# A change to a kernel

A Trainium2 kernel in Tile. Each change is traced through the code before it is run; then its result is given, and at the end why.

## The inputs

From the reference program:

~~~python
D_MODEL = 1024
BATCH = 1
SEQ = 1024
DEPTH = 2
GRID_W = 64
CTX_LEN = 256
W_CONV = D_MODEL
W_LRU = D_MODEL
W_EVEN = W_CONV + W_LRU
N_LRU_HEADS = 8
LRU_HEAD_DIM = W_LRU // N_LRU_HEADS
CONV_WIDTH = 31
CONV_PAD = (15, 15)
SHORT_CONV_WIDTH = 4
SHORT_CONV_PAD = (2, 1)
LRU_C = 8.0
W_POOL = 2 * D_MODEL
POOL_WINDOWS = (2, 4, 8, 16)
N_POOL_GROUPS = len(POOL_WINDOWS)
POOL_GROUP_DIM = W_POOL // N_POOL_GROUPS
N_EVEN = (DEPTH + 1) // 2
N_ODD = DEPTH // 2
RMS_EPS = 1e-6
LN_EPS = 1e-5
kernel_name = "hybrid_conv_rglru_pool_prefix_dit"
_drawn_inputs = setup_inputs
def setup_inputs(seed: int = 0) -> dict:
    key = jax.random.key(seed)
    ks = jax.random.split(key, 32)
    f32 = jnp.float32
    def nrm(k, shape, s):
        return s * jax.random.normal(k, shape, f32)
    ua = jax.random.uniform(ks[20], (N_EVEN, 2, W_LRU), f32, 0.9, 0.999)
    pa = ua ** (1.0 / LRU_C)
    lam = jnp.log(pa) - jnp.log1p(-pa)
    return {
        "x": nrm(ks[0], (BATCH, SEQ, D_MODEL), 1.0),
        "c": nrm(ks[1], (BATCH, D_MODEL), 1.0),
        "ctx": nrm(ks[2], (BATCH, CTX_LEN, D_MODEL), 1.0),
        "c_ctx": nrm(ks[3], (D_MODEL,), 1.0),
        "norm_g": 1.0 + nrm(ks[4], (DEPTH, D_MODEL), 0.1),
        "mod_w": nrm(ks[5], (DEPTH, D_MODEL, 3 * D_MODEL), 0.5 * D_MODEL ** -0.5),
        "mod_b": nrm(ks[6], (DEPTH, 3 * D_MODEL), 0.02),
        "ev_w_in": nrm(ks[7], (N_EVEN, D_MODEL, 3 * W_CONV + 2 * W_LRU), D_MODEL ** -0.5),
        "ev_conv_w": nrm(ks[8], (N_EVEN, CONV_WIDTH, W_CONV), CONV_WIDTH ** -0.5),
        "ev_conv_b": nrm(ks[9], (N_EVEN, W_CONV), 0.02),
        "ev_ln_g": 1.0 + nrm(ks[10], (N_EVEN, W_CONV), 0.1),
        "ev_ln_b": nrm(ks[11], (N_EVEN, W_CONV), 0.02),
        "ev_sconv_w": nrm(ks[12], (N_EVEN, SHORT_CONV_WIDTH, W_LRU), SHORT_CONV_WIDTH ** -0.5),
        "ev_sconv_b": nrm(ks[13], (N_EVEN, W_LRU), 0.02),
        "ev_w_r": nrm(ks[14], (N_EVEN, 2, N_LRU_HEADS, LRU_HEAD_DIM, LRU_HEAD_DIM), LRU_HEAD_DIM ** -0.5),
        "ev_b_r": nrm(ks[15], (N_EVEN, 2, W_LRU), 0.02),
        "ev_w_i": nrm(ks[16], (N_EVEN, 2, N_LRU_HEADS, LRU_HEAD_DIM, LRU_HEAD_DIM), LRU_HEAD_DIM ** -0.5),
        "ev_b_i": nrm(ks[17], (N_EVEN, 2, W_LRU), 0.02),
        "ev_lam": lam,
        "ev_w_out": nrm(ks[18], (N_EVEN, W_EVEN, D_MODEL), W_EVEN ** -0.5),
        "od_w_in": nrm(ks[21], (N_ODD, D_MODEL, 2 * W_POOL), D_MODEL ** -0.5),
        "od_w_grp": nrm(ks[22], (N_ODD, N_POOL_GROUPS, POOL_GROUP_DIM, POOL_GROUP_DIM), POOL_GROUP_DIM ** -0.5),
        "od_scale": 1.0 + nrm(ks[23], (N_ODD, W_POOL), 0.1),
        "od_w_out": nrm(ks[24], (N_ODD, W_POOL, D_MODEL), W_POOL ** -0.5),
        "final_g": 1.0 + nrm(ks[25], (D_MODEL,), 0.1),
    }
def setup_inputs(seed=0):
    import zlib
    import numpy as np
    out = dict(_drawn_inputs(seed))
    spreads = {}
    factors = {'ctx': 9.584,
     'ev_conv_b': 8.0,
     'ev_ln_g': 6.256,
     'ev_ln_b': 32.485,
     'ev_b_r': 51.438,
     'ev_b_i': 25.016,
     'od_scale': 3.492}
    for name, (base, spread) in spreads.items():
        noise = np.random.default_rng([zlib.crc32(name.encode()), seed]).standard_normal(out[name].shape)
        drawn = base * np.exp(spread * noise) if base else spread * noise
        out[name] = __import__('jax').numpy.asarray(drawn.astype(out[name].dtype))
    for name, factor in factors.items():
        out[name] = (out[name] * factor).astype(out[name].dtype)
    return out
~~~

## The kernel

This version passes the check below. Parts that the changes do not touch are left out, as marked.

~~~python
from contextlib import ExitStack
import numpy as np
import concourse.bass as bass
import concourse.tile as tile
from concourse import mybir
from concourse._compat import with_exitstack
F32 = mybir.dt.float32
F32R = mybir.dt.float32r
AF = mybir.ActivationFunctionType
ALU = mybir.AluOpType
PSUM = bass.MemoryType.PSUM
P = 128
S = 1024
C = 256
E = C + S
D = 1024
KT = D // P
# ... lines 18 to 44 left out
def body(ctx, tc, xT, ctxT, cc, ccol, modT, modW, win, gw, wout, wu, grp, wg, wo1, small, edge, ident, outT):
# ... lines 46 to 61 left out
    def xtile(name, dt=F32):
        return xpool.tile([P, S], dt, tag="x", name=name)
# ... lines 64 to 84 left out
    def load(out, src):
        with ExitStack() as lctx:
            if chain[0] is not None:
                lctx.enter_context(tc.issue_after(chain[0].ins))
            d = nc.sync.dma_start(out, src)
            if chain[0] is not None:
                chain[0] = d
    def wload(src, name, eng, n=D, out=None):
        raw = wpool.tile([P, n], F32, tag="wr", name=f"wr_{name}")
        load(raw, src)
# ... lines 95 to 111 left out
        for _ in mm3_steps(ps, w, xs, cols, ks):
# ... lines 113 to 157 left out
    def rstd_cols(acc, name, idD, rpool, wn, marks=None):
        n = acc.shape[-1]
        nt = n // P
        ps, root = banks(f"ms_{name}", wn)
        r = rpool.tile([P, H // P], F32, tag=f"rc_{name}", name=f"rc_{name}")[:, :nt]
        for c in range(nt):
            nc.tensor.matmul(ps[:, c : c + 1], acc[:, c * P : (c + 1) * P], ones[:, 0:1], start=True, stop=True)
        root_done = nc.scalar.activation(r, ps[:, :nt], AF.Sqrt, bias=eps_r)
        if marks is not None:
            marks.append(root_done)
        nc.vector.reciprocal(r, r)
        t = ttile(f"dg_{name}")[:, :n]
        nc.vector.tensor_tensor(out=t.rearrange("p (c t) -> p c t", t=P),
                                in0=idD.unsqueeze(1).to_broadcast([P, nt, P]),
                                in1=r.unsqueeze(2).to_broadcast([P, nt, P]), op=mult)
        nc.tensor.matmul(root[:, :n], ones, t, start=True, stop=True)
        return root[:, :n]
    m0 = base.tile([P, 2, 3 * KT], F32, name="m0")
    a0 = base.tile([P, 2, KT], F32, name="a0")
    m1 = base.tile([P, 1, 3 * KT], F32, name="m1")
    a1 = base.tile([P, 1, KT], F32, name="a1")
    def mod_tile(t, l, m, raw, vecs, junk):
        for i, vec in enumerate(vecs):
            nc.vector.scalar_tensor_tensor(out=junk, in0=raw, scalar=1.0, in1=vec,
                                           op0=mult, op1=mult, accum_out=t[:, i, m : m + 1])
        n = len(vecs)
        v = t[:, :n, m]
        nc.vector.tensor_tensor(out=v, in0=v, in1=col(O_MB + l * 3 * KT + m).to_broadcast([P, n]), op=add)
    def mod_scale(t, a, l, k):
        n = t.shape[1]
        nc.vector.scalar_tensor_tensor(out=a[:, :, k], in0=t[:, :, KT + k], scalar=1.0,
                                       in1=col(O_NG + l * KT + k).to_broadcast([P, n]), op0=add, op1=mult)
    def load_c(i, t, part=slice(0, D)):
        nc.sync.dma_start(t, cc[i, part].partition_broadcast(P))
        nc.scalar.activation(t, t, AF.Silu)
    def fold(g, raw_tile, out_tile, g_tile, w_tile, kps):
        gh, gl = [], []
        raws = []
        for i in range(2):
            raws.append(raw_tile(f"graw_{g}_{i}"))
            load(raws[i], grp[g, i])
        yield
        for i, raw in enumerate(raws):
            th = g_tile(f"gh_{g}_{i}", F32R)
            tl = g_tile(f"gl_{g}_{i}", F32R)
            if g == 3:
                split_small(raw, th, tl)
            else:
                split(raw, th, tl, nc.vector)
            gh += [th[:, 0:H], th[:, H:D]]
            gl += [tl[:, 0:H], tl[:, H:D]]
        yield
        ws = []
        for n, kp in enumerate(kps):
            raw = wr_tile(f"wr_wu_{g}_{kp}")
            load(raw, wu[g, kp])
            ws.append([w_tile[n](f"w{c}_wu_{g}_{kp}", F32R) for c in "hl"])
            split_small(raw, *ws[n])
        yield
        for kp, (wh, wl) in zip(kps, ws):
            for s in range(2):
                ps = psum(f"fold_{g}_{kp}_{s}")
                for i in range(4):
                    kc = slice(i * 2 * P + s * P, i * 2 * P + (s + 1) * P)
                    for w, x in ((wh, gh), (wh, gl), (wl, gh)):
                        on("pe", nc.tensor.matmul, ps, w[:, kc], x[i], start=(i == 0 and w is wh and x is gh),
                           stop=(i == 3 and w is wl))
                        if (s, i, w) != (1, 3, wl):
                            yield
                dst = wfold[g][:, :, 2 * kp : 2 * kp + 2, :]
                o = out_tile(f"fo_{g}_{kp}_{s}")
                nc.scalar.copy(o, ps)
                nc.scalar.dma_start(dst[:, :, s, :].rearrange("m p c -> p m c"),
                                    o.rearrange("p (m c) -> p m c", c=P))
            yield
    def wr_tile(name):
        return wpool.tile([P, D], F32, tag="wr", name=name)
    fo_kept, fold_end, between = [], [None], []
    KP = KT // 2
    def fold_store():
# ... lines 238 to 243 stand in the diff
            raw = (whole_tile if g < 2 else xtile)(f"graw_{g}_{i}")
            load(raw, grp[g, i])
            if g:
                th, tl = g_tile(i)
                split_small(raw, th, tl)
                for t, l in ((th, gh), (tl, gl)):
                    l += [t[:, h] for h in HALF]
            else:
                gs += [raw[:, h] for h in HALF]
                if i == 0:
                    w0 = wpool.tile([P, D], F32, tag="wr", name="wu_0_0")
                    load(w0, wu[0, 0])
            if g == 1:
                yield
        if g != 1:
            yield
        for kp in kps:
            if g == 0:
                w = w0 if kp == 0 else wpool.tile([P, D], F32, tag=("wh", "wl", "wr")[kp - 1], name=f"wu_{g}_{kp}")
                if kp:
# ... lines 264 to 271 stand in the diff
            yield
            ps = [psum(f"fold_{g}_{kp}_{s}") for s in range(2)]
            n = len(parts)
            def part(s, p):
                for i in range(4):
                    kc = slice(i * 2 * P + s * P, i * 2 * P + (s + 1) * P)
                    with ExitStack() as octx:
                        if g == 1 and fold_end[0] is not None:
                            octx.enter_context(tc.issue_after(fold_end[0].ins))
                        mm = nc.tensor.matmul(ps[s], parts[p][0][:, kc], parts[p][1][i], start=(p + i == 0),
                                              stop=(p == n - 1 and i == 3))
                    if g == 1:
                        fold_end[0] = mm
            def result(s):
                dst = wfold[g][:, :, 2 * kp : 2 * kp + 2, :]
# ... lines 287 to 296 stand in the diff
                    if between:
                        between.pop(0)()
                result(s)
                if s == 0 and (g, kp) == (0, KP - 1):
                    yield
            yield
    EVAC = 1000
    cpool = tc.alloc_tile_pool(name="cpool", bufs=1)
    cth = [cpool.tile([P, D], F32R, name=f"cth{i}") for i in range(2)]
    ctl = [cpool.tile([P, D], F32R, name=f"ctl{i}") for i in range(2)]
    cL = cpool.tile([P, D], F32, name="cL")
    hh, hl, ch, cl = [], [], [], []
    with ExitStack() as sctx:
        fpool = sctx.enter_context(tc.tile_pool(name="fpool", bufs=8))
        gpool = sctx.enter_context(tc.tile_pool(name="gpool", bufs=4))
        spool = sctx.enter_context(tc.tile_pool(name="spool", bufs=1))
        sp = sctx.enter_context(tc.tile_pool(name="sp", bufs=1, space=PSUM))
        def fo_tile(name):
            return fpool.tile([P, H], F32, tag="fo", name=name)
        def g_tile(name):
            return gpool.tile([P, D], F32R, tag="g", name=name)
        def g_pair(g):
            return lambda i: (cth[i], ctl[i]) if g == 1 else [g_tile(f"g{n}_{g}_{i}") for n in "hl"]
        def whole_tile(name):
            return gpool.tile([P, D], F32, tag="g", name=name)
        folds = (u for g in range(3) for u in fold_early(g, EARLY[g], fo_tile, g_pair(g), whole_tile))
        def fold_some(n):
            for _ in range(n):
                next(folds, None)
        cps = [sp.tile([P, D], F32, name=f"c_{i}") for i in range(2)]
        cx = [spool.tile([P, D], F32, name=f"cx_{i}") for i in range(2)]
        xs = []
        acc = [atile("ssq0"), atile("ssq1")]
        ssq = psum("ssq")
        accc = spool.tile([P, C], F32, name="ssqc")
        def sumsq(acc_, v, n, first, name, eng):
            if first:
                nc.scalar.activation(acc_[:, :n], v, AF.Square)
            else:
                q = ttile(name)
                nc.scalar.activation(q[:, :n], v, AF.Square)
                eng.tensor_tensor(out=acc_[:, :n], in0=acc_[:, :n], in1=q[:, :n], op=add)
        junk = spool.tile([P, D], F32, name="junk")
        mraw = {}
        def load_mod(m):
            mraw[m] = dtile(f"mod0_{m}")
            load(mraw[m], modT[0, m])
        def factor(k, bias):
            nc.scalar.activation(a0[:, :, k], m0[:, :, KT + k], AF.Identity, scale=col(O_NG + k), bias=bias)
        small_steps = []
        def dots(m, held=False):
            raw = mraw.pop(m)
            for i in range(2):
                nc.vector.scalar_tensor_tensor(out=junk, in0=raw, scalar=1.0, in1=cps[i], op0=mult, op1=mult,
                                               accum_out=m0[:, i, m : m + 1])
            def step():
                with tc.high_priority(offset=EVAC):
                    if m < KT:
                        nc.scalar.activation(m0[:, :, m], m0[:, :, m], AF.Identity, bias=col(O_MB + m))
                    else:
                        factor(m - KT, mbng[:, m - KT : m - KT + 1])
            if held:
                small_steps.append(step)
            else:
                step()
        def modulation(k):
            for m in (k, KT + k):
                load_mod(m)
            for m in (k, KT + k):
                dots(m)
        idx = spool.tile([P, P], F32, name="idx")
        ccv = spool.tile([P, KT, 2], F32, name="ccv")
        rows_raw = {}
        def load_rows(j):
            for q in range(KT // KW):
                rows_raw[j, q] = dtile(f"modw_{j}_{q}")
                load(rows_raw[j, q][:, : KW * KR * P], modW[j, q])
        def mod_rows():
            whole = psum("modr")
            fold_end[0] = spread[0]
# ... lines 377 to 403 left out
        def modulate(k):
            t = xs[k]
            shift = m0[:, 0, k : k + 1]
            for h in range(2):
                nc.vector.scalar_tensor_tensor(out=t[:, HALF[h]], in0=t[:, HALF[h]], scalar=a0[:, 0, k : k + 1],
                                               in1=rx[h], op0=mult, op1=mult)
            th, tl = dtile(f"h0h_{k}", F32R), dtile(f"h0l_{k}", F32R)
            with tc.high_priority(offset=EVAC):
                high_[0] = nc.scalar.activation(th, t, AF.Identity, bias=shift)
            nc.vector.scalar_tensor_tensor(out=tl, in0=t, scalar=shift, in1=th.bitcast(F32), op0=add, op1=sub)
            hh.append(th)
            hl.append(tl)
        squared = [None] * 2
        def x_load(k):
            t = xtile(f"x_{k}")
            load(t, xT[k])
            xs.append(t)
# ... lines 421 to 447 left out
        def ctx_load(i):
            load(cx[i].rearrange("p (k n) -> p k n", n=C), ctxT[4 * i : 4 * i + 4].rearrange("k p n -> p k n"))
            if i == 0:
                csum.append(psum("csum"))
# ... lines 452 to 458 left out
                        nc.scalar.activation(q, v, AF.Square)
                        nc.vector.tensor_tensor(out=csum[0][:, :C] if i + q4 < 4 else accc, in0=csum[0][:, :C], in1=q, op=add)
        csum = []
        def ctx_scale():
            ps, rt = csum[0][:, C : 2 * C], ttile("sq_c")[:, :C]
            nc.tensor.matmul(ps, ones, accc, start=True, stop=True)
            nc.scalar.activation(rt, ps, AF.Sqrt, bias=eps_r)
            nc.vector.reciprocal(accc, rt)
            for k in range(KT):
                i, q4 = k // 4, k % 4
                cs = slice(q4 * C, (q4 + 1) * C)
                v, th, tl = [t[:, cs] for t in (cx[i], cth[i], ctl[i])]
                shift = m0[:, 1, k : k + 1]
                nc.vector.scalar_tensor_tensor(out=v, in0=v, scalar=a0[:, 1, k : k + 1], in1=accc, op0=mult, op1=mult)
                nc.scalar.activation(th, v, AF.Identity, bias=shift)
                nc.vector.scalar_tensor_tensor(out=tl, in0=v, scalar=shift, in1=th.bitcast(F32), op0=add, op1=sub)
                ch.append(th)
                cl.append(tl)
        def x_cols(h):
            n = H // P
            ps = psum(f"ms_x{h}")
            r = spool.tile([P, n], F32, name=f"rc_x{h}")
            for c in range(n):
                squared[1] = nc.tensor.matmul(ps[:, c : c + 1], acc[h][:, c * P : (c + 1) * P], ones[:, 0:1], start=True, stop=True)
            nc.scalar.activation(r, ps[:, :n], AF.Sqrt, bias=eps_r)
            nc.vector.reciprocal(r, r)
            t = ttile(f"dg_x{h}")
            nc.vector.tensor_tensor(out=t.rearrange("p (c t) -> p c t", t=P),
                                    in0=idx.unsqueeze(1).to_broadcast([P, n, P]),
                                    in1=r.unsqueeze(2).to_broadcast([P, n, P]), op=mult)
            return ps, t
        def x_spread(ps, t):
            spread[0] = nc.tensor.matmul(ps, ones, t, start=True, stop=True)
            return ps
        spread = [None]
        mbng = spool.tile([P, KD], F32, name="mbng")
        fold_some(1)
        load_mod(0)
        fold_some(2)
        load(sm[:, NL:], small[:, NL:])
        with tc.high_priority(offset=EVAC):
            decay_rates()
            nc.vector.scalar_tensor_tensor(out=mbng, in0=col(O_MB + KT, KD), scalar=1.0, in1=col(O_NG, KD),
                                           op0=add, op1=mult)
        dots(0, True)
        load_mod(KT)
        dots(KT, True)
        x_load(0)
        fold_some(2)
        x_load(1)
        load_mod(1)
        dots(1, True)
        x_load(2)
        load_mod(KT + 1)
        dots(KT + 1, True)
        x_load(3)
        fold_some(2)
        x_load(4)
        load_mod(2)
        dots(2, True)
        x_load(5)
        x_load(6)
        fold_some(2)
        x_load(7)
        load(ccv, ccol)
        nc.scalar.activation(ccv, ccv, AF.Silu)
        load(idx, ident)
        load_mod(KT + 2)
        dots(KT + 2, True)
        with tc.issue_after(squared[0].ins):
            nc.scalar.activation(a1[:, 0, 0:1], eps_l, AF.Sqrt)
            for step in small_steps:
                step()
        with tc.high_priority(offset=EVAC):
            rx = [x_cols(h) for h in range(2)]
        with tc.issue_after(squared[1].ins):
            fold_some(1)
        load_mod(3)
        dots(3)
        fold_some(1)
# ... lines 539 to 565 stand in the diff
        modulate(6)
        modulate(7)
        fold_some(1)
        fold_some(1)
        wxb = wload(win[3 * KT], "xb0", nc.gpsimd)
        ctx_load(0)
# ... lines 572 to 580 stand in the diff
    pc = ctx.enter_context(tc.tile_pool(name="pc", bufs=1, space=PSUM, reuse_waits="tile"))
    last = {}
    def on(eng, f, *args, **kw):
        with ExitStack() as octx:
            if eng in last:
                octx.enter_context(tc.issue_after(last[eng].ins))
            last[eng] = f(*args, **kw)
        return last[eng]
    def act(*args, **kw):
        return on("act", nc.scalar.activation, *args, **kw)
    def cast(dst, src):
        return on("act", nc.scalar.copy, dst, src)
    def gp(*args, **kw):
        return on("pool", nc.gpsimd.tensor_tensor, *args, **kw)
    def mm3_fixed(ps, w, xs, cols):
        hi, lo = w
        xh, xl = xs
        for k in range(KT):
            kc = slice(k * P, (k + 1) * P)
            on("pe", nc.tensor.matmul, ps, hi[:, kc], xh[k][:, cols], start=(k == 0), stop=False)
            on("pe", nc.tensor.matmul, ps, hi[:, kc], xl[k][:, cols], start=False, stop=False)
            on("pe", nc.tensor.matmul, ps, lo[:, kc], xh[k][:, cols], start=False, stop=(k == KT - 1))
            yield
    def all_of(steps):
        for _ in steps:
            pass
    def raw_load(src, name):
        raw = wpool.tile([P, D], F32, tag="wr", name=f"wr_{name}")
        nc.sync.dma_start(raw, src)
        return raw
    def raw_split(raw, name):
        hi = wpool.tile([P, D], F32R, tag="wh", name=f"wh_{name}")
        lo = wpool.tile([P, D], F32R, tag="wl", name=f"wl_{name}")
        cast(hi, raw)
        gp(out=lo, in0=raw, in1=hi.bitcast(F32), op=sub)
        return hi, lo
    us = []
    NT = 15
    wsum = base.tile([P, KT, NT], F32, name="wsum")
    taps = col(O_CONVW, KT * 31).rearrange("p (j k) -> p j k", k=31)
    nc.vector.tensor_tensor(out=wsum, in0=taps[:, :, 0 : 2 * NT : 2], in1=taps[:, :, 1 : 2 * NT : 2], op=add)
    edges = base.tile([P, KT], F32, name="edges")
    edge_junk = base.tile([P, 8], F32, name="edge_junk")
    lnacc = [atile("lnsum0"), atile("lnsum1")]
    fixed = [True]
    def vec(f, **kw):
        return on("vec", f, **kw) if fixed[0] else f(**kw)
    def tap(acc_, src, w, o, dst=None):
        a, b = max(0, -o), H - max(0, o)
        vec(nc.vector.scalar_tensor_tensor, out=(acc_ if dst is None else dst)[:, a:b], in0=src[:, a + o : b + o],
            scalar=w, in1=acc_[:, a:b], op0=mult, op1=add)
        if dst is not None:
            vec(nc.vector.tensor_copy, out=dst[:, b:], in_=acc_[:, b:])
    def conv(j):
        acc_, late = banks(f"conv{j}", 0)
        ue, uo = us[j][:, 0::2], us[j][:, 1::2]
        ub = uo if j >= NSPREAD else both_sum(j)
        bias, edge_ = col(O_CONVB + j), edges[:, j : j + 1]
        w = lambda k: col(O_CONVW + 31 * j + k)
        both = lambda n: wsum[:, j, n : n + 1] if n < NT else w(30)
        vec(nc.vector.tensor_scalar, out=acc_, in0=ue, scalar1=w(15), scalar2=None, op0=mult)
        yield
        vec(nc.vector.tensor_scalar, out=late, in0=uo, scalar1=w(16), scalar2=None, op0=mult)
        yield
        for n in range(NT + 1):
            if n < NT - 1 and n != 7:
                tap(acc_, ue, w(2 * n + 1), n - 7)
                yield
            if n != 8:
                tap(late, uo, w(2 * n), n - 8)
                yield
        if ub is uo:
            edge_sum(j)
            vec(nc.vector.tensor_tensor, out=uo, in0=uo, in1=ue, op=add)
            yield
        tap(acc_, ue, w(2 * NT - 1), NT - 1 - 7, ue)
        yield
        vec(nc.vector.scalar_tensor_tensor, out=acc_, in0=ub, scalar=both(7), in1=ue, op0=mult, op1=sub)
        yield
        vec(nc.vector.scalar_tensor_tensor, out=ue, in0=ue, scalar=bias, in1=late, op0=add, op1=add)
# ... lines 661 to 709 left out
    with ExitStack() as actx:
# ... lines 711 to 783 left out
        for j in range(KT):
# ... lines 785 to 824 left out
            u = xtile(f"u{j}")
            us.append(u)
# ... lines 827 to 938 left out
    def wquad_begin(src, name, ring):
        raw = []
        for i in range(2):
            r = wpool.tile([P, D], F32, tag="wr", name=f"wr_{name}_{i}")
            loaded[0] = nc.sync.dma_start(r, src[i])
            raw.append(r)
# ... lines 945 to 961 left out
    def wquad(src, name, ring, late=False):
        raw = []
        for i in range(2):
            r = wpool.tile([P, D], F32, tag="wr", name=f"wr_{name}_{i}")
            loaded[0] = nc.sync.dma_start(r, src[i])
            raw.append(r)
# ... lines 968 to 1041 left out
    def gated(n, between):
# ... lines 1043 to 1051 left out
        bh.append(th)
        bl.append(tl)
# ... lines 1054 to 1103 left out
    def ln_add(j, h):
        if j > 0:
            vec(nc.vector.tensor_tensor, out=lnacc[h][:, :H] if j == KT - 1 else lnsq[h],
                in0=lnsq[h], in1=lsq.pop((j, h)), op=add)
# ... lines 1108 to 1235 left out
    for i in range(KH):
# ... lines 1237 to 1257 left out
        for name, v in zip(BOPS[4:], (t3, b22, t4)):
            kept[name].append(v)
# ... lines 1260 to 1266 left out
    for name in BOPS[4:]:
        operand(ya, name, dtile, "ya")
        for i in range(KH):
            splits.append(lambda i=i, name=name: split_op(ya, name, i, kept[name][i]))
# ... lines 1271 to 1284 left out
    def norm_cols(h, mm):
        if h:
            nps.append(banks("ms_n1", 0))
# ... lines 1288 to 1296 left out
        nps[h].append(r)
        if h:
            norm_diag(h)
    def norm_diag(h):
        r = nps[h].pop()
# ... lines 1302 to 1305 left out
        nps[h].append(t)
# ... lines 1307 to 1313 left out
    def woa(m, w, ahead):
        for q in range(2):
            x1[m + q] = xtile(f"x1_{m + q}")
# ... lines 1317 to 1333 left out
    fold2 = fold(2, wr_tile, vtile, d2tile, [wring_tile] * 2, (2, 3))
# ... lines 1335 to 1344 left out
        for _ in range(n):
# ... lines 1346 to 1371 left out
        for _ in range(2):
# ... lines 1373 to 1390 left out
        for _ in f:
# ... lines 1392 to 1402 left out
    for i in range(KH):
# ... lines 1404 to 1413 left out
        blocks.append((b11, b21, b22, t3))
# ... lines 1415 to 1475 left out
    def y_operand(ops, part, name, raw_tile, alloc):
        hi, lo = [], []
        for q in range(2):
# ... lines 1479 to 1481 left out
            hi.append(alloc(f"y{part}_{name}h{q}", F32R))
            lo.append(alloc(f"y{part}_{name}l{q}", F32R))
# ... lines 1484 to 1508 left out
    for m in range(0, NK, 2):
        wv = wv0 if m == 0 else v_weights(m, ring_x)
        if m == 0:
            for i in range(4):
# ... lines 1513 to 1516 left out
                vps.append(vp)
# ... lines 1518 to 1557 left out
        if m == NK - 2:
            y_operands(0, iter([dtile] + [xtile] * (4 - 1)), BOPS[:4])
# ... lines 1560 to 1563 left out
        if m == NK - 2:
            with tc.issue_after(silu[0].ins):
                y_operands(0, iter([xtile] * 7), BOPS[4:])
# ... lines 1567 to 1587 left out
    for m in range(0, KT, 2):
# ... lines 1589 to 1605 left out
        def nxt():
# ... lines 1607 to 1610 left out
            y_operands(1, iter([xtile]), BOPS[3:4])
            return w
        if m == KT - 2:
            with tc.issue_after(loaded[0].ins):
                y_operands(1, iter([xtile] * 2), BOPS[1:3])
        w = quad(w, f"wo0_{m}", yops[0], put, nxt)
        if m == 2:
            with tc.issue_after(loaded[0].ins):
                y_operands(1, iter([xtile]), BOPS[:1], lambda name, dt: xtile(name, dt))
    def x2_load(m):
        with tc.issue_after(loaded[0].ins):
            for k in (m, m + 1):
                x1[k] = (xtile if k < KH else dtile)(f"x2_{k}")
# ... lines 1624 to 1739 left out
    wb, _, _ = last_half0(m, wa, ahead)
# ... lines 1741 to 1759 left out
        for _ in range(n):
# ... lines 1761 to 1788 left out
    for _ in out0:
# ... lines 1790 to 1804 left out
    for _ in range(3):
        next(out1)
    dg2 = fin_diag(*sums2)
    for _ in out1:
# ... lines 1809 to 1811 left out
    for _ in fin_out(second, root2, rr2, 2, GAINED):
        pass
def layout(i):
# ... lines 1815 to 1836 left out
    wu = od_in[:, : 2 * D]
    wu = wu.reshape(4, 2 * P, 4, 4, P).transpose(2, 0, 4, 3, 1)
    wu = wu.reshape(4, 4, P, 4 * 2 * P)
# ... lines 1840 to 1858 left out
    return {
# ... lines 1860 to 1869 left out
        "wu": f(wu),
# ... lines 1871 to 1877 left out
def kernel(**inputs):
# ... lines 1879 to 1882 left out
    for name, a in arrays.items():
        args.append(nc.dram_tensor(name, a.shape, mybir.dt.from_np(a.dtype), kind="ExternalInput").ap())
    args.append(nc.dram_tensor("outT", (KT, P, S), F32, kind="ExternalOutput").ap())
# ... lines 1886 to 1890 left out
~~~

## The check

Each version is built for the chip and then run in the instruction-level simulator with its race detector on. The run must end, and the outputs must be finite and agree with the reference within bounds. A version can fail by a data race, a semaphore race, a deadlock, NaN or inf, wrong values, a read of memory that it has not written, or a refusal by the build. The simulator fills memory that was never written with NaN and refuses most reads of bytes that still belong to an earlier tile. Tile gives a tile its slot at its first write; tiles of one tag take their slots in the order in which the code first writes them, while other ready work may be reordered; a deadlock over slots is found when the kernel is built.

## Change 1, to the kernel above

~~~diff
--- before.py
+++ after.py
@@ -238,6 +238,10 @@
         for _ in range(2):
             load(*fo_kept.pop(0))
     EARLY = ((0, 1, 2, 3), (0, 1, 2, 3), (0, 1))
+    wraw = {}
+    def load_wu(kp):
+        wraw[kp] = wr_tile(f"wu_1_{kp}")
+        load(wraw[kp], wu[1, kp])
     def fold_early(g, kps, out_tile, g_tile, whole_tile):
         gs, gh, gl = [], [], []
         for i in range(2):
@@ -264,8 +268,13 @@
                     load(w, wu[g, kp])
                 parts = ((w, gs),)
             else:
-                w = (wr_tile if g < 2 else xtile)(f"wu_{g}_{kp}")
-                load(w, wu[g, kp])
+                if g == 1 and kp not in wraw:
+                    load_wu(kp)
+                if g == 1:
+                    w = wraw.pop(kp)
+                else:
+                    w = xtile(f"wu_{g}_{kp}")
+                    load(w, wu[g, kp])
                 wh, wl = [wpool.tile([P, D], F32R, tag=t, name=f"{t}_wu_{g}_{kp}") for t in ("wh", "wl")]
                 split_small(w, wh, wl)
                 parts = ((wh, gh), (wh, gl), (wl, gh))
@@ -287,10 +296,7 @@
                 o = out_tile(f"fo_{g}_{kp}_{s}")
                 nc.scalar.copy(o, ps[s])
                 ends_ = dst[:, :, s, :].rearrange("m p c -> p m c"), o.rearrange("p (m c) -> p m c", c=P)
-                if g:
-                    nc.sync.dma_start(*ends_)
-                else:
-                    fo_kept.append(ends_)
+                fo_kept.append(ends_)
             for s in range(2):
                 for p in range(n):
                     part(s, p)
@@ -539,27 +545,34 @@
         with tc.high_priority(offset=EVAC):
             rx = [x_spread(*r) for r in rx]
         load_rows(1)
-        fold_some(1)
-        fold_some(1)
+        fold_some(2)
         load_rows(0)
+        load_mod(KT + 3)
+        load_mod(4)
+        load_wu(1)
+        load_mod(KT + 4)
+        fold_store()
         mod_rows()
         fold_some(1)
-        load_mod(KT + 3)
+        load_mod(5)
+        load_wu(2)
+        load_mod(KT + 5)
         dots(KT + 3)
         modulate(0)
         modulate(1)
         modulate(2)
-        load_mod(4)
         dots(4)
         fold_some(1)
-        load_mod(KT + 4)
         dots(KT + 4)
+        fold_store()
+        load_wu(3)
         fold_some(1)
         modulate(3)
-        fold_store()
-        modulation(5)
+        dots(5)
+        dots(KT + 5)
         modulate(4)
         fold_some(1)
+        fold_store()
         fold_some(1)
         fold_store()
         modulate(5)
@@ -572,9 +585,12 @@
         ctx_load(1)
         nc.scalar.copy(cL, cps[0])
         fold_store()
+        fold_store()
         fold_some(3)
         fold_store()
         fold_some(2)
+        fold_store()
+        fold_store()
         with tc.high_priority(offset=EVAC):
             ctx_scale()
         chain[0] = None
~~~

### Trace

1. The diff, hunk by hunk.
 - Hunk 1 adds `wraw` and `load_wu(kp)`, which allocates a "wr" tile and loads `wu[1, kp]` on the chained sync queue.
 - Hunk 2 makes `fold_early` for g == 1 take its raw tile from `wraw`. For g == 2 it still uses `xtile`.
 - Hunk 3 drops the direct `nc.sync.dma_start(*ends_)` for g > 0. Every result now goes into `fo_kept`.
 - Hunk 4 moves the `load_mod` calls ahead, places `load_wu(1..3)`, adds and moves `fold_store()` calls, and turns `modulation(5)` into separate loads and dots.
 - Hunk 5 adds three `fold_store()` calls around the last `fold_some` calls. Touched: tags "wr", "fo" (8 slots) and that of `dtile`, and the DRAM target `wfold`.

2. Yields of `fold_early`, needed to place each result.
 - g=0 has one yield after the grp loads, then two per kp, and one extra for kp 3 (`(g, kp) == (0, KP - 1)`, KP = 4). That is 1 + 8 + 1 = 10, with eight results.
 - g=1 has two yields in the grp loop and two per kp: 10, so numbers 11 to 20, with eight results.
 - g=2, `EARLY[2] = (0, 1)`, has 1 + 4 = 5: numbers 21 to 25, with four results.

3. The visible `fold_some` calls reach 1, 3, 5, 7, 9, 10, 11, then 13 (the new `fold_some(2)`), 14, 15, 16, 17, 18, 19, 20, 23, 25. All 25 yields are reached, so all 20 results are produced. The final one, (g=2, kp=1, s=1), is put into `fo_kept` just before yield 25.

4. Is each new raw tile loaded before its split?
 - wu_1_0: at yield 13 `kp not in wraw` is true, so `load_wu(0)` runs there.
 - wu_1_1 is loaded before `mod_rows()` and popped at yield 15.
 - wu_1_2 is loaded after yield 14 and popped at 17.
 - wu_1_3 is loaded before yield 16 and popped at 19. Names and data agree.

5. Can "wr" slots deadlock? `load_wu(2)` runs while wu_1_1 is still unsplit; wu_1_0 was split at yield 13. `load_wu(3)` comes after the split of wu_1_1. The pool size is in an unprinted line, but `wquad_begin` writes two "wr" tiles before anything later in it can release them, so at least two exist. That suffices.

6. Are the `mraw` tiles right? `load_mod(KT + 3)`, `load_mod(4)`, `load_mod(KT + 4)`, then 5 and KT + 5, each precede their `dots`, and each key is popped once. More `dtile` slots are live together: three more before `mod_rows()`, and four (4, KT+4, 5, KT+5) while `modulate(0..2)` takes six. The tag's size is in omitted lines; `hh` and `hl` alone keep 16 `dtile`s through `modulate(7)`, so the early peak has room apart from the row tiles, whose number is not printed. No definite cycle shows.

7. Does the "fo" ring of eight work with delayed stores? Number the results 0 to 19.
 - Before the change, `fo_kept` held only g=0: eight entries, popped by the four visible `fold_store()` calls.
 - New: store 1 (results 0, 1) precedes yield 14, which writes 8 and 9.
 - Store 2 (2, 3) precedes yield 16, which writes 10 and 11.
 - Store 3 (4, 5) precedes yield 18, which writes 12 and 13.
 - Store 4 (6, 7) precedes yield 20, which writes 14 and 15.
 - Stores 5 and 6 (8 to 11) precede yields 23 and 25, which write 16 to 19. Each slot is released by a store earlier in program order, so neither a slot cycle nor a pop from an empty list arises.

8. Are all twenty results stored? After `fold_some(3)` comes store 7 (12, 13). After `fold_some(2)` come the two added calls, stores 8 (14, 15) and 9 (16, 17). Next are `ctx_scale()` and `chain[0] = None`, and the `with` block ends. Nine stores at two pops (`for _ in range(2)`) make 18. Results 18 and 19 stay in the list.

9. Which bytes are those? `dst = wfold[g][:, :, 2 * kp : 2 * kp + 2, :]` with g = 2, kp = 1: `wfold[2][:, :, 2:4, :]`, both s halves. Before the change they were written by the `if g: nc.sync.dma_start(*ends_)` branch, which hunk 3 removed.

10. Could something else write them?
 - The later `fold2 = fold(2, ..., (2, 3))` covers only kp 2 and 3, i.e. indices 4:8.
 - A hidden `fold_store()` reached on the passing path would have popped an empty list, because that version's eight entries were exactly used by its four visible calls.
 - Nothing printed flushes the remainder.

11. What does the reader meet? The loads of folded group 2 are in omitted lines, but group 2's folded weight needs every input-row block, and kp 0, 1, 2 and 3 are its four parts. One quarter has no writer on any schedule. The simulator holds NaN in such memory, and the load takes bytes never written.

12. Weighing: the tile order, raw loads and ring order hold up. The certain fault is the missing tenth `fold_store()`, independent of scheduling. It is met as a read of the unwritten part of `wfold[2]`; the NaN there is the nearest alternative label. The `dtile` pressure is only a possible fault and ranks below. The forecast is a failure by a read of never-written memory.

Verdict before the run: it reads memory that it has not written, or goes out of bounds (chance of passing: 4 in 100).

### Result

The version produced NaN or inf.

~~~text
NonfiniteError: wfold2_80 has 32768 nan elements, 25%
~~~

## Trying a fix

Step 8 found it. One row block of `wfold[2]` is 128 by 1024 elements; the unstored slice `2:4` holds 128 × 2 × 128 = 32768, the message's 25% of `wfold2_80`. A tenth `fold_store()` must follow the last `fold_some(2)`, where results 18 and 19 exist.

~~~diff
--- before.py
+++ after.py
@@ -590,4 +590,5 @@
         fold_store()
         fold_some(2)
+        fold_store()
         fold_store()
         fold_store()
~~~

Ten calls at two pops match the twenty results, and the last pair is stored while `fpool` is open and the queue chain is set. The two tiles are already written, so no slot is added to the eight of tag "fo". The failing run got past the build, which speaks for the slot order. A race or wrong value behind the NaN remains possible, but no printed line points to one. Chance of passing: 90 in 100.

The patched version passed the check.

The run confirms that the tenth `fold_store()` removes the NaN and that the tag "fo" takes the last pair; it was not run on a chip. The patch cures the fault: the missing write now happens. It gives up nothing of the change, since the early loads and delayed stores stay. That `wfold2_80` is one block along the first axis (`m`) of `wfold[2]`, which the cause calls a row block and states flatly, is a guess at left-out lines, though count and share fit it.

## Why change 1 failed

Every result put into `fo_kept` must be stored to `wfold` before it is read there; in this kernel only `fold_store()` does that, and it pops two. The rule comes from the kernel's own code. Before the change, the direct store under `if g:` on the sync queue wrote the group-2 results without any such call. A chip would be harmed too (not run): nothing writes that quarter there either, so the matmuls would use whatever the DRAM held.

The trace in hindsight. The forecast of a failure was right, and by the true cause, but its kind was not: the check reported NaN, which step 12 ranked second. Step 8 decided it, and steps 9 and 10 placed the leftover pair and found no other printed writer. Recounting the yields (10, 10, 5), the store order and the slot reuse gives the same numbers. Step 12 is false in its choice of a read of never-written memory over NaN as the reported failure. Step 11 inferred the reader from left-out lines, and the message supports that. Steps 5 and 6 partly rest on pool sizes that are left out; since the patched version keeps the same early loads and passes, neither doubt became a deadlock.

To carry over. When a change turns direct stores into a queue drained by hand-placed calls, count all entries appended over every loop against the calls times the pops per call, and name the destination of any left over.
